# A change to a kernel

A Trainium2 kernel in Tile for eight cores. Each change is traced through the code before it is run; then its result is given, and at the end why.

## The inputs

From the reference program:

~~~python
D_MODEL = 1024
BATCH = 1
SEQ = 256
DEPTH = 2
HEAD_DIM = 64
N_Q_HEADS = 8
N_KV_HEADS = 2
GQA_GROUP = N_Q_HEADS // N_KV_HEADS
ATTN_WIDTH = N_Q_HEADS * HEAD_DIM
KV_WIDTH = N_KV_HEADS * HEAD_DIM
WINDOW = 128
BLOCK = 128
CONV_WIDTH = D_MODEL - ATTN_WIDTH
CONV_KERNEL = 31
IN_PROJ_WIDTH = ATTN_WIDTH + 2 * KV_WIDTH + 2 * CONV_WIDTH
D_FF_DENSE = 2816
N_EXPERTS = 8
TOP_K = 2
D_FF_EXPERT = 3584
N_DENSE = (DEPTH + 1) // 2
N_MOE = DEPTH // 2
NORM_EPS = 1e-6
kernel_name = "hybrid_swa_sink_conformer_moe"
_drawn_inputs = setup_float32
def setup_float32(seed: int = 0) -> dict:
    key = jax.random.key(0)
    ks = jax.random.split(key, 24)
    f32 = jnp.float32
    nrm = lambda k, shape, scale: jax.random.normal(k, shape, f32) * scale
    return {
        "x": nrm(ks[0], (BATCH, SEQ, D_MODEL), 1.0),
        "attn_norm_g": 1.0 + nrm(ks[1], (DEPTH, D_MODEL), 0.02),
        "w_in": nrm(ks[2], (DEPTH, D_MODEL, IN_PROJ_WIDTH), D_MODEL ** -0.5),
        "q_norm_g": 1.0 + nrm(ks[3], (DEPTH, HEAD_DIM), 0.02),
        "k_norm_g": 1.0 + nrm(ks[4], (DEPTH, HEAD_DIM), 0.02),
        "sinks": nrm(ks[5], (DEPTH, N_Q_HEADS), 0.5),
        "conv_w": nrm(ks[6], (DEPTH, CONV_KERNEL, CONV_WIDTH), CONV_KERNEL ** -0.5),
        "conv_b": nrm(ks[7], (DEPTH, CONV_WIDTH), 0.02),
        "conv_ln_g": 1.0 + nrm(ks[8], (DEPTH, CONV_WIDTH), 0.02),
        "conv_ln_b": nrm(ks[9], (DEPTH, CONV_WIDTH), 0.02),
        "w_out": nrm(ks[10], (DEPTH, D_MODEL, D_MODEL), D_MODEL ** -0.5),
        "ffn_norm_g": 1.0 + nrm(ks[11], (DEPTH, D_MODEL), 0.02),
        "dense_w_gate": nrm(ks[12], (N_DENSE, D_MODEL, D_FF_DENSE), D_MODEL ** -0.5),
        "dense_w_up": nrm(ks[13], (N_DENSE, D_MODEL, D_FF_DENSE), D_MODEL ** -0.5),
        "dense_w_down": nrm(ks[14], (N_DENSE, D_FF_DENSE, D_MODEL), D_FF_DENSE ** -0.5),
        "w_router": nrm(ks[15], (N_MOE, D_MODEL, N_EXPERTS), D_MODEL ** -0.5),
        "moe_w_gate": nrm(ks[16], (N_MOE, N_EXPERTS, D_MODEL, D_FF_EXPERT), D_MODEL ** -0.5),
        "moe_w_up": nrm(ks[17], (N_MOE, N_EXPERTS, D_MODEL, D_FF_EXPERT), D_MODEL ** -0.5),
        "moe_w_down": nrm(ks[18], (N_MOE, N_EXPERTS, D_FF_EXPERT, D_MODEL), D_FF_EXPERT ** -0.5),
    }
def setup_float32(seed=0):
    import zlib
    import numpy as np
    out = dict(_drawn_inputs(seed))
    spreads = {}
    factors = {'q_norm_g': 3.058, 'k_norm_g': 5.324, 'sinks': 2.879}
    for name, (base, spread) in spreads.items():
        noise = np.random.default_rng([zlib.crc32(name.encode()), seed]).standard_normal(out[name].shape)
        drawn = base * np.exp(spread * noise) if base else spread * noise
        out[name] = __import__('jax').numpy.asarray(drawn.astype(out[name].dtype))
    for name, factor in factors.items():
        out[name] = (out[name] * factor).astype(out[name].dtype)
    return out
def setup_inputs():
    return {k: jnp.asarray(v).astype(jnp.bfloat16) for k, v in setup_float32(0).items()}
~~~

## The kernel

This version passes the check below. Parts that the changes do not touch are left out, as marked.

~~~python
import numpy as np
from concourse import bass, mybir
F32 = mybir.dt.float32
F16 = mybir.dt.float16
BF16 = mybir.dt.bfloat16
U32 = mybir.dt.uint32
I32 = mybir.dt.int32
ACT = mybir.ActivationFunctionType
ALU = mybir.AluOpType
AX = mybir.AxisListType
ALL8 = ("core_a", "core_b", "hbm")
GROUPS = [list(range(8))]
P = 128
T = 256
KD = 8
FF = 352
FF_TILES = [(0, 128), (128, 128), (256, 96)]
NFE = 28
EPS = 1e-6
WINDOW = 4
WINDOW_LAST = 7
LAST_SPLIT = (0, 8, 16, 22, 26, 28)
WARM_START = 6
WARM = 4
def input_shard_spec():
    return {
        "sinks": (None, ALL8),
        "conv_w": (None, None, ALL8),
        "conv_b": (None, ALL8),
        "conv_ln_g": (None, ALL8),
        "conv_ln_b": (None, ALL8),
        "w_out": (None, None, ALL8),
        "ffn_norm_g": (None, ALL8),
        "dense_w_gate": (None, None, ALL8),
        "dense_w_up": (None, None, ALL8),
        "dense_w_down": (None, ALL8, None),
        "moe_w_gate": (None, ALL8, None, None),
        "moe_w_up": (None, ALL8, None, None),
        "moe_w_down": (None, ALL8, None, None),
    }
def _bf16(a):
    import ml_dtypes
    return a.astype(ml_dtypes.bfloat16)
def _core_table():
    tab = np.zeros((8, 128, 2), np.float32)
    for h in range(8):
        tab[h, :, 0] = 2.0 ** (-(h + 1))
        tab[h, :, 1] = h
    return tab
def kernel(tc, ins, outs):
    nc = tc.nc
    out = outs[0]
    pid = nc.partition_id()
    core_tab = nc.inline_tensor(_core_table(), name="core_tab")
    kv = pid // 4
    lo, hi = slice(0, 64), slice(64, 128)
    with (
        tc.sbuf_pool(name="cst", bufs=1) as cp,
        tc.sbuf_pool(name="moew", bufs=1) as wp,
        tc.psum_pool(name="ps", bufs=7) as pp,
        tc.psum_pool(name="warm", bufs=1) as wpp,
    ):
        def psum(shape, dt=F32, name="ps"):
            return pp.tile(shape, dt, tag="ps", name=name)
        def ct(shape, dt, name):
            return cp.tile(shape, dt, name=name)
        ident = ct([P, P], F32, "ident")
        ident16 = ct([P, P], F16, "ident16")
        cst = ct([P, 192], BF16, "cst")
        cst2 = ct([P, 384], BF16, "cst2")
        identb = cst[:, 0:128]
        stacked = cst[:, 128:192]
        tri = cst2[:, 0:128]
        iota256 = cst2[:, 128:384]
        ones_b = ct([P, P], BF16, "ones_b")
        ones_f = ct([P, 1], F32, "ones_f")
        xT = ct([P, T], F32, "xT")
        xtail = ct([P, 2, P], F32, "xtail")
        scat = ct([P, 2, T], BF16, "scat")
        xe = ct([P, KD, T], BF16, "xe")
        wr = ct([P, KD, 8], BF16, "wr")
        half_neg = ct([P, 4], F32, "half_neg")
        pwarm = wpp.tile([P, 512], F32, name="pwarm")
        n_i = ct([1, 3], I32, "n_i")
        wgate = wp.tile([P, KD, 3584], BF16, name="wgate")
        wup = wp.tile([P, KD, 3584], BF16, name="wup")
        lp_cm = tc.sbuf_pool(name="layers", bufs=1, side="right")
        lp = lp_cm.__enter__()
        zp_cm = tc.sbuf_pool(name="layer0", bufs=1)
        zp = zp_cm.__enter__()
        def lt(shape, dt, name, tag=None):
            return lp.tile(shape, dt, name=name, tag=tag or name)
        def zt(shape, dt, name, tag=None):
            return zp.tile(shape, dt, name=name, tag=tag or name)
        xb = [zt([P, 1024], BF16, f"xb{t}", f"z{t}") for t in range(2)]
        wmix = [zt([P, KD, 320], BF16, "wmix0"), lt([P, KD, 320], BF16, "wmix1")]
        wo = [zt([P, KD, 128], BF16, "wo0"), lt([P, KD, 128], BF16, "wo1")]
        dwg = zt([P, KD, FF], BF16, "dwg")
        dwu = zt([P, KD, FF], BF16, "dwu")
        dwd = zt([P, 3, 1024], BF16, "dwd")
        rows = lt([35, 128], BF16, "rows")
        rows_c = lt([16, 128], BF16, "rows_c")
        rows_g = lt([8, 128], BF16, "rows_g")
        hs = lt([P, 288], F16, "hs")
        g1_16 = lt([P, 1], BF16, "g1_16")
        convb = lt([1, 2, 64], BF16, "convb")
        sink16 = lt([P, 2], BF16, "sink16")
        per_core = lt([P, 2], F32, "per_core")
        band = lt([P, 256], BF16, "band")
        bias = lt([P, 256], BF16, "bias")
        engines = (
            mybir.EngineType.PE,
            mybir.EngineType.Activation,
            mybir.EngineType.DVE,
            mybir.EngineType.SP,
            mybir.EngineType.Pool,
        )
        order_cm = tc.manual_schedule(engines=set(engines))
        order_cm.__enter__()
        x_in = ins["x"][0].rearrange("(t p) d -> p t d", p=P)
        nc.vector.memset(rows_c[:], 0.0)
        nc.vector.memset(rows[:], 0.0)
        nc.gpsimd.memset(identb, 0.0)
        nc.gpsimd.affine_select(
            out=identb, in_=identb, pattern=[[-1, 128]], compare_op=ALU.not_equal, fill=1.0, base=0, channel_multiplier=1
        )
        nc.sync.dma_start(out=xb[0][:], in_=x_in[:, 0, :])
        nc.scalar.dma_start(out=xb[1][:], in_=x_in[:, 1, :])
        nc.scalar.dma_start(out=rows_g[:], in_=ins["attn_norm_g"][0].rearrange("(k p) -> k p", p=P))
        nc.vector.memset(ones_b[:], 1.0)
        nc.vector.memset(ones_f[:], 1.0)
        nc.vector.memset(half_neg[:], -0.5)
        nc.vector.memset(hs[:], 0.0)
        act_ready = lt([1, 1], F32, "act_ready")
        nc.scalar.activation(act_ready[:], half_neg[0:1, 0:1], ACT.Exp)
        def load_conv_w(eng, l, dst, o):
            eng.dma_start(out=dst[o : o + 15, :], in_=ins["conv_w"][l, 0:30].rearrange("(i two) c -> i (two c)", two=2))
            eng.dma_start(out=dst[o + 15 : o + 16, 0:64], in_=ins["conv_w"][l, 30:31])
        load_conv_w(nc.gpsimd, 0, rows_c, 0)
        nc.gpsimd.dma_start(out=convb[:], in_=ins["conv_b"].rearrange("(o l) c -> o l c", o=1))
        nc.gpsimd.dma_start(out=rows[11:13, 0:64], in_=ins["q_norm_g"][:, :])
        nc.gpsimd.dma_start(out=rows[13:15, 0:64], in_=ins["k_norm_g"][:, :])
        nc.gpsimd.dma_start(out=rows[15:17, 0:64], in_=ins["conv_ln_g"][:, :])
        nc.gpsimd.dma_start(out=rows[17:19, 0:64], in_=ins["conv_ln_b"][:, :])
        nc.gpsimd.dma_start(out=rows[9:11, :], in_=ins["ffn_norm_g"][:, :])
        load_conv_w(nc.gpsimd, 1, rows, 19)
        stream, queue = [], []
        data_dep = mybir.DependencyInfo(mybir.DependencyClass.Sync, mybir.DependencyReason.DATA)
        def feed(n, after=None, window=WINDOW):
            first = True
            while n > 0 and queue:
                dst, src, size = queue.pop(0)
                ld = nc.sync.dma_start(out=dst, in_=src)
                n -= size
                flying = 0
                for earlier, s in reversed(stream):
                    flying += s
                    if flying >= window:
                        tc.add_manual_dep(ld.ins, earlier.ins.name, data_dep, reason="bound the loads in flight")
                        break
                if first and after is not None:
                    tc.add_manual_dep(ld.ins, after.ins.name, data_dep, reason="leave the queues to the exchange")
                first = False
                stream.append((ld, size))
        def chunk(dst, src, size=1):
            queue.append((dst, src, size))
        def load_win(l, load):
            w = ins["w_in"][l].rearrange("(k p) c -> p k c", p=P)
            for c, src in (
                (0, pid * 64),
                (64, kv * 64 + 512),
                (128, kv * 64 + 640),
                (192, pid * 64 + 768),
                (256, pid * 64 + 1280),
            ):
                load(wmix[l][:, :, c : c + 64], w[:, :, bass.ds(src, 64)])
        def load_wo(l):
            chunk(wo[l][lo], ins["w_out"][l, 0:512].rearrange("(r p) c -> p r c", p=64))
            chunk(wo[l][hi], ins["w_out"][l, 512:1024].rearrange("(r p) c -> p r c", p=64))
        load_win(0, lambda dst, src: nc.sync.dma_start(out=dst, in_=src))
        chunk(per_core[:], core_tab[bass.ds(pid, 1)].rearrange("o p f -> (o p) f"), 0)
        load_wo(0)
        for k in range(0, KD, 4):
            for w, nm in ((dwg, "dense_w_gate"), (dwu, "dense_w_up")):
# ... lines 185 to 194 left out
        for c in range(7):
            s = slice(c * 512, (c + 1) * 512)
            step = 2 if c < 4 else 4
            for w, src in ((wgate, wg_src), (wup, wu_src)):
                for k in range(0, KD, step):
                    chunk(w[:, k : k + step, s], src[:, k : k + step, s], step // 2)
        def warm(n):
            for _ in range(n):
                nc.tensor.matmul(
                    pwarm[:], lhsT=ones_b[:], rhs=ones_b[:].unsqueeze(1).to_broadcast([P, 4, P]), start=True, stop=True
                )
        def rsqrt(dst, src, n):
            nc.gpsimd.tensor_tensor(out=dst, in0=src, in1=half_neg[:, 0:n], op=ALU.pow)
        xg = [lt([P, KD, P], F16, f"xg{t}") for t in range(2)]
        vx = lt([P, 2], F32, "vx")
        rs = ct([P, 2], F32, "rs")
        rsh = lt([P, 2], F32, "rsh")
        warm(WARM_START)
        vec_g = lt([P, 8], F32, "vec_g")
        pvg = psum([P, 8], BF16)
        nc.vector.tensor_copy(ident[:], identb)
        nc.vector.tensor_copy(ident16[:], identb)
        nc.vector.tensor_tensor(out=stacked, in0=identb[:, 0:64], in1=identb[:, 64:128], op=ALU.add)
        ss0 = lt([P, 2], F32, "ss0")
        junk = zt([P, 1024], F32, "junk", "junk")
        def square(t):
            nc.scalar.activation(junk[:], xb[t][:], ACT.Square, accum_out=ss0[:, t : t + 1])
# ... lines 222 to 232 left out
        g_ffn = [vecs[:, 9:10], vecs[:, 10:11]]
        def make_diag(l, taps, eng):
            eng.tensor_tensor(
                out=diag[l][:],
                in0=stacked.unsqueeze(1).to_broadcast([P, 16, 64]),
                in1=taps.unsqueeze(2).to_broadcast([P, 16, 64]),
                op=ALU.mult,
            )
        def first_stats():
            nc.vector.tensor_scalar(vx[:], ss0[:], 1.0 / 256, 4 * EPS, op0=ALU.mult, op1=ALU.add)
            rsqrt(rsh[:], vx[:], 2)
        for t in range(2):
            pxa, pxb = psum([P, 5, P], BF16), psum([P, 3, P], BF16)
            for k in range(KD):
                dst = pxa[:, k, :] if k < 5 else pxb[:, k - 5, :]
                nc.tensor.transpose(dst, xb[t][:, k * P : (k + 1) * P], identb)
            if t == 0:
                nc.tensor.transpose(pvg[:], rows_g[:], identb[0:8, 0:8])
                nc.vector.tensor_copy(vec_g[:], pvg[:])
            for k in range(5):
# ... lines 253 to 256 left out
        with nc.allow_non_contiguous_dma(reason="small vectors"):
            nc.gpsimd.dma_start(out=sink16[:], in_=ins["sinks"].rearrange("l o -> o l").to_broadcast([P, 2]))
            nc.gpsimd.dma_start(
                out=g1_16[:], in_=ins["attn_norm_g"][1, bass.ds(pid * 128, 128)].rearrange("(p o) -> p o", o=1)
            )
        pvc = psum([P, 16], BF16)
        nc.tensor.transpose(pvc[:], rows_c[:], identb[0:16, 0:16])
        nc.vector.tensor_copy(taps0[:], pvc[:])
        make_diag(0, taps0[:], nc.vector)
        def transpose_vectors():
            pvec = psum([P, 64], BF16)
            nc.tensor.transpose(pvec[:, 0:35], rows[:], identb[0:35, 0:35])
            return pvec
        def vectors(pvec):
            nc.vector.tensor_copy(sink[:], sink16[:])
            nc.vector.tensor_copy(vecs[:], pvec[:, 0:35])
            nc.vector.scalar_tensor_tensor(
                out=gqk[:], in0=vecs[lo, 11:13], scalar=0.125, in1=vecs[lo, 13:15], op0=ALU.mult, op1=ALU.mult
            )
            nc.vector.tensor_scalar(lnh[lo, :], vecs[lo, 15:19], 0.5, None, op0=ALU.mult)
        def own_transpose():
            pt = psum([P, T], BF16)
            for t in range(2):
                nc.tensor.transpose(pt[:, t * P : (t + 1) * P], xb[t][:, bass.ds(pid * 128, 128)], identb)
            return pt
        def own_scales():
            nc.vector.tensor_copy(g_att1_t[:], g1_16[:])
            nc.vector.tensor_copy(me[:], per_core[:, 1:2])
        tsl = [slice(0, P), slice(P, 2 * P)]
        def residual():
            pd = [psum([P, P]) for _ in range(2)]
            for t in range(2):
                nc.tensor.matmul(pd[t][:], lhsT=ident[:], rhs=xT[:, tsl[t]], start=True, stop=False)
            return pd
        def bcast(cc, dst, src, sem):
            return cc.remote_dma_broadcast_einops(dst, src, remote_sem=sem, repeat="R p f -> S p R f")
        def alltoall(cc, dst, src, sem):
            return cc.remote_dma_broadcast_einops(dst, src, remote_sem=sem, rearrange="R p S f -> S p R f")
        st_all = lt([P, KD, 2], F32, "st_all")
        def send_update(cc, sems, pd, accumulate, g, loads, first=None, pause=None, between=None, early_loads=False):
# ... lines 297 to 300 left out
            def square_sum(t):
                nc.tensor.matmul(pst[:, t : t + 1], lhsT=sq[:, tsl[t]], rhs=ones_f[:], start=True, stop=True)
            for t in range(2):
                accumulate(t)
# ... lines 305 to 315 left out
            if first is not None:
                warm(2)
            nc.vector.tensor_scalar(st_own[:], pst[:], 1.0 / 256, EPS / 2, op0=ALU.mult, op1=ALU.add)
            if early_loads:
                feed(loads, ready)
# ... lines 321 to 328 left out
        def take_stats():
            nc.vector.tensor_reduce(out=vx[:], in_=st_all[:].rearrange("p r t -> p t r"), axis=AX.X, op=ALU.add)
            rsqrt(rsh[:], vx[:], 2)
        def take_scale():
            nc.vector.tensor_scalar(rs[:], rsh[:], 2.0, None, op0=ALU.mult)
        def project_in(l, t, width, c0):
            pp_t = psum([P, width])
            for k in range(KD):
                nc.tensor.matmul(
                    pp_t[:],
                    lhsT=xg[t][:, k, :],
                    rhs=wmix[l][:, k, c0 : c0 + width],
                    start=k == 0,
                    stop=k == KD - 1,
                )
            return pp_t
        def mixer(l, g_next, loads_stats, loads, first=None, begun=()):
# ... lines 346 to 357 left out
            def square_qk(t):
                sq = lt([P, 128], F32, f"qsq{t}")
                nc.scalar.activation(sq[:], pqkv[t][:, 0:128], ACT.Square)
                return sq
            def sum_qk(t, sq):
                nc.vector.tensor_reduce(
                    out=ss[:, t, :], in_=sq[:].rearrange("p (a d) -> p a d", a=2), axis=AX.X, op=ALU.add
                )
            def sigmoid(t):
                th = lt([P, 64], F32, f"th{t}")
                nc.scalar.activation(th[:], pug[t][:, 64:128], ACT.Tanh, scale=rsh[:, t : t + 1])
                ths.append(th)
            def gated(t):
                us = lt([P, 64], F32, f"us{t}")
                nc.vector.scalar_tensor_tensor(
                    out=us[:], in0=ths[t][:], scalar=1.0, in1=pug[t][:, 0:64], op0=ALU.add, op1=ALU.mult
                )
                ht = lt([P, 2, 64], F16, f"ht{t}")
                nc.vector.tensor_scalar(
                    ht[:], us[:].unsqueeze(1).to_broadcast([P, 2, 64]), rsh[:, t : t + 1], None, op0=ALU.mult
                )
                hts.append(ht)
# ... lines 380 to 382 left out
            def transpose_gated(t):
                ph = [psum([P, P], F16) for _ in range(2)]
                for half in ph:
                    nc.tensor.transpose(half[:], hts[t][:].rearrange("p a c -> p (a c)"), ident16[:])
                nc.scalar.copy(hs[hi, 29 + t * P : 29 + (t + 1) * P], ph[1][hi, :])
                nc.vector.tensor_copy(hs[lo, 30 + t * P : 30 + (t + 1) * P], ph[0][lo, :])
            def convolve(t):
                pc = psum([P, 64])
                for i in range(16):
                    nc.tensor.matmul(
                        pc[:],
                        lhsT=hs[:, 2 * i + t * P : 2 * i + (t + 1) * P],
                        rhs=diag[l][:, i, :],
                        start=i == 0,
                        stop=False,
                    )
                nc.tensor.matmul(pc[:], lhsT=ones_b[0:1, :], rhs=convb[:, l, :], start=False, stop=True)
                pcs.append(pc)
            cat = [lt([P, KD, P], F16, f"cat{t}") for t in range(2)]
# ... lines 402 to 421 left out
            nc.vector.scalar_tensor_tensor(
# ... lines 423 to 426 left out
                op0=ALU.mult,
                op1=ALU.add,
            )
            rsqrt(rq[:].rearrange("p t a -> p (t a)"), ss[:].rearrange("p t a -> p (t a)"), 4)
            if l == 0:
                nc.gpsimd.iota(
                    band[:], pattern=[[1, 256]], base=-128, channel_multiplier=-1, allow_small_or_imprecise_dtypes=True
                )
                for pattern, base, cm, op in (([[-1, 256]], 128, 1, ALU.is_ge), ([[1, 256]], 0, -1, ALU.is_gt)):
                    nc.gpsimd.affine_select(
                        out=band[:], in_=band[:], pattern=pattern, compare_op=op, fill=-1e30, base=base, channel_multiplier=cm
                    )
# ... lines 439 to 488 left out
            for t in range(2):
                nc.tensor.matmul(psc[t][:], lhsT=identb, rhs=bias[:, 128 - 128 * t : 256], start=True, stop=False)
            nc.tensor.matmul(psc[0][:], lhsT=qT[:, 0:128], rhs=kT[:, 0:128], start=False, stop=True)
            nc.tensor.matmul(psc[1][:], lhsT=qT[:, 128:256], rhs=kT[:], start=False, stop=True)
            warm(3)
            mx = lt([P, 2], F32, "mx")
# ... lines 495 to 509 left out
            for t in range(2):
                nc.vector.bn_aggr(mv[:, t, :], cst_all[:, :, 6 * t : 6 * t + 6])
            nc.vector.tensor_scalar(ve[:], mv[:, :, 1], EPS, None, op0=ALU.add)
            rsqrt(cr[:], ve[:], 2)
            po = [psum([P, 64]) for _ in range(2)]
            def transpose_probs(t):
                ppt = psum([P, 128 + 128 * t], F16)
                for i in range(1 + t):
                    o = (t + i) * P
                    nc.tensor.transpose(ppt[:, i * P : (i + 1) * P], pr[:, o : o + P], ident16[:])
                if t == 0:
                    nc.vector.tensor_copy(pT[:, spans[t]], ppt[:])
                else:
                    nc.scalar.copy(pT[:, spans[t]], ppt[:])
            def weigh(t):
                for i in range(1 + t):
                    o = (t + i) * P
                    nc.tensor.matmul(po[t][:], lhsT=pT[:, o : o + P], rhs=v[:, i, :], start=i == 0, stop=i == t)
            def total_probs(t):
                u = slice(t, t + 1)
                nc.vector.tensor_tensor(out=sm[:, u], in0=sm[:, u], in1=se[:, u], op=ALU.add)
                nc.vector.reciprocal(sm[:, u], sm[:, u])
            pcv = [psum([64, T], F16) for _ in range(2)]
# ... lines 533 to 536 left out
            def attn_out(t):
                nc.vector.tensor_scalar(pre[t][:, 0:64], po[t][:], sm[:, t : t + 1], None, op0=ALU.mult)
                nc.tensor.transpose(pat[:, tsl[t]], pre[t][:, 0:64], ident16[:])
            def conv_norm(t):
                nc.vector.tensor_scalar(
                    pre[t][:, 64:128], cv[t][:], mv[:, t, 0:1], cr[:, t : t + 1], op0=ALU.subtract, op1=ALU.mult
                )
            def conv_out(t):
                for half in pcv:
                    nc.tensor.transpose(half[:, tsl[t]], pre[t][:, 64:128], ident16[:])
                nc.scalar.activation(
                    ct2[t][lo, :], pcv[0][:, tsl[t]], ACT.Tanh, scale=lnh[lo, l : l + 1], bias=lnh[lo, 2 + l : 3 + l]
                )
                nc.vector.tensor_scalar(
                    cy[t][lo, :], pcv[1][:, tsl[t]], lnh[lo, l : l + 1], lnh[lo, 2 + l : 3 + l], op0=ALU.mult, op1=ALU.add
                )
            def attn_copy(t):
                nc.scalar.copy(cat_own[t][lo, :], pat[:, tsl[t]])
            def gate(t):
                return nc.vector.scalar_tensor_tensor(
                    out=cat_own[t][hi, :], in0=ct2[t][lo, :], scalar=1.0, in1=cy[t][lo, :], op0=ALU.add, op1=ALU.mult
                )
            transpose_probs(0)
# ... lines 560 to 585 left out
            def project(t):
                for r in range(KD):
                    nc.tensor.matmul(pd[t][:], lhsT=wo[l][:, r, :], rhs=cat[t][:, r, :], start=False, stop=r == KD - 1)
# ... lines 589 to 601 left out
        def dense_up(t):
# ... lines 603 to 608 left out
            nc.scalar.activation(tg[:], pg[:], ACT.Tanh, scale=rsh[:, t : t + 1])
            nc.vector.scalar_tensor_tensor(out=tg[:], in0=tg[:], scalar=1.0, in1=pg[:], op0=ALU.add, op1=ALU.mult)
            nc.vector.scalar_tensor_tensor(
                out=hm[:], in0=tg[:], scalar=rs2[:, t : t + 1], in1=pu[:], op0=ALU.mult, op1=ALU.mult
            )
            return hm
        def dense_transpose(t, hm):
            pht = [psum([P, 2, P], F16), psum([96, P], F16)]
            for i, (o, n) in enumerate(FF_TILES):
                dst = pht[0][:, i, :] if i < 2 else pht[1][:]
                nc.tensor.transpose(dst, hm[:, o : o + n], ident16[:])
            nc.scalar.copy(hT[:, 0:2, tsl[t]], pht[0][:])
            nc.vector.tensor_copy(hT[0:96, 2, tsl[t]], pht[1][:])
        def dense_down(t, m):
            py = psum([P, 4, P])
            for j in range(4):
                for i, (o, n) in enumerate(FF_TILES):
                    nc.tensor.matmul(
                        py[:, j, :],
                        lhsT=dwd[0:n, i, (m + j) * P : (m + j + 1) * P],
                        rhs=hT[0:n, i, tsl[t]],
                        start=i == 0,
                        stop=i == 2,
                    )
            return py
        def keep_part(t, m, py):
            if m == 0:
                return nc.vector.tensor_copy(part[t][:, m : m + 4, :], py[:])
            return nc.scalar.copy(part[t][:, m : m + 4, :], py[:])
        make_diag(1, vecs[:, 19:35], nc.gpsimd)
        nc.gpsimd.affine_select(
            out=tri, in_=ones_b[:], pattern=[[1, 128]], compare_op=ALU.is_gt, fill=0.0, base=0, channel_multiplier=-1
        )
        nc.gpsimd.iota(
            iota256, pattern=[[1, 256]], base=0, channel_multiplier=0, allow_small_or_imprecise_dtypes=True
        )
        hm0 = dense_up(0)
# ... lines 646 to 648 left out
        ) as cc:
            sems = cc.sems
            dense_transpose(0, hm0)
            py = dense_down(0, 0)
            dense_transpose(1, hm1)
            keep_part(0, 0, py)
            keep_part(0, 4, dense_down(0, 4))
            incs = [alltoall(cc, recv[0][:], part[0][:], sems[0])]
            ready = keep_part(1, 0, dense_down(1, 0))
            feed(3, ready)
            keep_part(1, 4, dense_down(1, 4))
            incs.append(alltoall(cc, recv[1][:], part[1][:], sems[1]))
            pd = residual()
            for t in range(2):
                cc.wait_inc(sems[t], incs[t], acquire=[recv[t][:]])
            def total(t):
                for c in range(KD):
                    nc.tensor.matmul(pd[t][:], lhsT=ident16[:], rhs=recv[t][:, c, :], start=False, stop=c == KD - 1)
            def router_weights():
                pwr = psum([P, 8, KD], BF16)
                for e in range(8):
                    nc.tensor.transpose(pwr[:, e, :], wr8[:].rearrange("k (p e) -> k e p", e=8)[:, e, :], identb[0:8, 0:8])
                nc.vector.tensor_copy(wr[:], pwr[:].rearrange("p e k -> p k e"))
                warm(3)
            begun = []
            send_update(
                cc, sems[2:], pd, total, g_att1, 7,
                pause=router_weights, between=lambda: begun.append(project_in(1, 0, 192, 0)),
            )
        zp_cm.__exit__(None, None, None)
        la_cm = tc.sbuf_pool(name="late_a", bufs=1, reuse_waits="tile")
        la = la_cm.__enter__()
        wdown_a = la.tile([P, NFE, 512], BF16, name="wdown_a")
        for c in range(2):
            s = slice(c * 256, (c + 1) * 256)
            for k in range(0, NFE, 7):
                chunk(wdown_a[:, k : k + 7, s], wd_src[:, k : k + 7, s], 2)
        mv = ct([P, 2, 8], F32, "mv")
        mi = lt([P, 2, 8], U32, "mi")
        sel = ct([P, 2, 2], F32, "sel")
        mask = lt([P, 2], F32, "mask")
        mask16 = lt([P, 2], BF16, "mask16")
        xtok = [lt([P, 1024], F16, f"xtok{t}") for t in range(2)]
        pxs = []
        def route(t):
            plg = psum([P, 8])
            for k in range(KD):
                nc.tensor.matmul(plg[:], lhsT=xg[t][:, k, :], rhs=wr[:, k, :], start=k == 0, stop=k == KD - 1)
            nc.vector.max_with_indices(mv[:, t, :], mi[:, t, :], plg[:])
            for c in range(2):
                px = psum([P, 512], F16)
                for k in range(4):
                    nc.tensor.transpose(px[:, k * P : (k + 1) * P], xg[t][:, 4 * c + k, :], ident16[:])
                s = slice(c * 512, (c + 1) * 512)
                if t == 1:
                    pxs.append(px)
                elif c == 1:
                    nc.vector.tensor_copy(xtok[t][:, s], px[:])
                else:
                    nc.scalar.copy(xtok[t][:, s], px[:])
        mixer(1, g_ffn[1], 9, 100, lambda: route(0), begun)
        take_stats()
        route(1)
        nc.vector.tensor_scalar(sel[:], mi[:, :, 0:2], me[:], None, op0=ALU.is_equal)
        nc.vector.tensor_tensor(out=mask16[:], in0=sel[:, :, 0], in1=sel[:, :, 1], op=ALU.add)
        take_scale()
        nc.vector.tensor_copy(mask[:], mask16[:])
        nc.vector.tensor_scalar(xtok[0][:], xtok[0][:], rs[:, 0:1], None, op0=ALU.mult)
        for c in range(2):
            nc.scalar.mul(xtok[1][:, c * 512 : (c + 1) * 512], pxs[c][:], rs[:, 1:2])
        ppos = psum([P, 3])
        for t in range(2):
            nc.tensor.matmul(ppos[0:1, 2:3], lhsT=mask16[:, t : t + 1], rhs=ones_b[:, 0:1], start=t == 0, stop=t == 1)
        nc.tensor.matmul(ppos[:, 0:1], lhsT=tri, rhs=mask16[:, 0:1], start=True, stop=True)
        nc.tensor.matmul(ppos[:, 1:2], lhsT=tri, rhs=mask16[:, 1:2], start=True, stop=False)
        nc.tensor.matmul(ppos[:, 1:2], lhsT=ones_b[:], rhs=mask16[:, 0:1], start=False, stop=True)
        warm(5)
        nc.vector.tensor_scalar(n_i[:, 0:1], ppos[0:1, 2:3], 1.0, None, op0=ALU.max)
        pos = ct([P, 2], F32, "pos")
        nc.vector.tensor_copy(pos[:], ppos[:, 0:2])
        over = ct([1, 2], F32, "over")
        nc.vector.tensor_scalar(over[:, 0:1], ppos[0:1, 2:3], 128.5, 127.0, op0=ALU.is_gt, op1=ALU.mult)
        nc.vector.tensor_scalar(over[:, 1:2], ppos[0:1, 2:3], -8.0, 768.0, op0=ALU.mult, op1=ALU.add)
        smat = lt([P, 2, T], BF16, "smat")
        wmat = ct([P, 2, T], BF16, "wmat")
        for t in range(2):
            nc.vector.tensor_scalar(
                smat[:, t, :], iota256, pos[:, t : t + 1], mask[:, t : t + 1], op0=ALU.is_equal, op1=ALU.mult
            )
        def extent(eng, i=0, most=T):
            reg = eng.shape_register(i)
            eng.move_shape([reg], [[(1, eng.value_load(n_i[0:1, i : i + 1], min_val=1, max_val=most))]])
            return reg
        n_pe, n_act, n_dve = extent(nc.tensor), extent(nc.scalar), extent(nc.vector)
        for k in range(KD):
            pe = psum([P, T])
            for t in range(2):
                nc.tensor.matmul(
                    pe[:].shape_from_register(n_pe),
                    lhsT=xtok[t][:, k * P : (k + 1) * P],
                    rhs=smat[:, t, :].shape_from_register(n_pe),
                    start=t == 0,
                    stop=t == 1,
                )
            if k % 2 == 0:
                nc.vector.tensor_copy(xe[:, k, :].shape_from_register(n_dve), pe[:].shape_from_register(n_dve))
            else:
                nc.scalar.activation(xe[:, k, :].shape_from_register(n_act), pe[:].shape_from_register(n_act), ACT.Copy)
        dl = ct([P, 2], F32, "dl")
        nc.vector.tensor_scalar(n_i[:, 1:2], over[:, 0:1], 1.0, None, op0=ALU.add)
        nc.vector.tensor_scalar(n_i[:, 2:3], over[:, 1:2], 1.0, 512.0, op0=ALU.max, op1=ALU.min)
        def combine_weights():
            w01 = ct([P, 2, 2], F32, "w01")
            comb = ct([P, 2], F32, "comb")
            nc.vector.tensor_scalar(w01[:, :, 0], dl[:], 1.0, None, op0=ALU.add)
            nc.vector.reciprocal(w01[:, :, 0], w01[:, :, 0])
            nc.vector.tensor_tensor(out=w01[:, :, 1], in0=dl[:], in1=w01[:, :, 0], op=ALU.mult)
            nc.vector.tensor_tensor(out=w01[:], in0=w01[:], in1=sel[:], op=ALU.mult)
            nc.vector.tensor_reduce(out=comb[:], in_=w01[:], axis=AX.X, op=ALU.add)
            for t in range(2):
                nc.vector.tensor_scalar(
                    wmat[:, t, :], iota256, pos[:, t : t + 1], comb[:, t : t + 1], op0=ALU.is_equal, op1=ALU.mult
                )
        def combine_transposes():
            pxt = psum([P, 2, P])
            for t in range(2):
                nc.tensor.transpose(pxt[:, t, :], xT[:, t * P : (t + 1) * P], ident[:])
            nc.vector.tensor_copy(xtail[:], pxt[:])
            for s in range(2):
                pw = psum([P, T], BF16)
                for t in range(2):
                    nc.tensor.transpose(pw[:, t * P : (t + 1) * P], wmat[:, t, s * P : (s + 1) * P], identb)
                nc.vector.tensor_copy(scat[:, s, :], pw[:])
        nc.vector.tensor_tensor(out=dl[:], in0=mv[:, :, 1], in1=mv[:, :, 0], op=ALU.subtract)
        nc.vector.tensor_tensor(out=dl[:], in0=dl[:], in1=rs[:], op=ALU.mult)
        nc.scalar.activation(dl[:], dl[:], ACT.Exp)
        silu_ready = ct([P, 2], F32, "silu_ready")
        nc.scalar.activation(silu_ready[:], dl[:], ACT.Silu)
        feed(100, window=WINDOW_LAST)
        lp_cm.__exit__(None, None, None)
        with tc.sbuf_pool(name="late", bufs=1, side="right", reuse_waits="tile") as mp:
            parts = [mp.tile([P, KD, P], BF16, name=f"part1{t}") for t in range(2)]
            recvs = [mp.tile([P, KD, P], BF16, name=f"recv1{t}") for t in range(2)]
            wdown_b = mp.tile([P, NFE, 512], BF16, name="wdown_b")
            for c in range(2):
                s = slice(c * 256, (c + 1) * 256)
                for k0, k1 in zip(LAST_SPLIT[:-1], LAST_SPLIT[1:]):
                    chunk(
                        wdown_b[:, k0:k1, s], wd_src[:, k0:k1, 512 + c * 256 : 512 + (c + 1) * 256], 2
                    )
            feed(100, window=WINDOW_LAST)
            hid = mp.tile([P, NFE, T], BF16, name="hid")
            sls = [mp.tile([P, T], F32, name=f"sl{i}") for i in range(2)]
            uls = [mp.tile([P, T], F32, name=f"ul{i}") for i in range(2)]
            yTs = [mp.tile([P, T], BF16, name=f"yT{i}") for i in range(2)]
            yts = [mp.tile([P, 2, P], BF16, name=f"yt{i}") for i in range(2)]
            for i in range(2):
                nc.gpsimd.memset(yts[i][:], 0.0)
                nc.gpsimd.memset(sls[i][:], 0.0)
                nc.gpsimd.memset(uls[i][:], 0.0)
                nc.gpsimd.memset(yTs[i][:], 0.0)
            for f in range(NFE):
                if f == 5:
                    combine_weights()
                if f == 12:
                    combine_transposes()
                if f == 16:
                    m_pe, m_act = (extent(eng, 1, P) for eng in (nc.tensor, nc.scalar))
                    w_pe = extent(nc.tensor, 2, 512)
                pg = psum([P, 2, T])
                for j, w in enumerate((wgate, wup)):
                    for k in range(KD):
                        nc.tensor.matmul(
                            pg[:, j, :].shape_from_register(n_pe),
                            lhsT=w[:, k, f * P : (f + 1) * P],
                            rhs=xe[:, k, :].shape_from_register(n_pe),
                            start=k == 0,
                            stop=k == KD - 1,
                        )
                sl = sls[f % 2]
                nc.scalar.activation(
                    sl[:].shape_from_register(n_act), pg[:, 0, :].shape_from_register(n_act), ACT.Silu
                )
                ul = uls[f % 2]
                nc.vector.tensor_copy(ul[:].shape_from_register(n_dve), pg[:, 1, :].shape_from_register(n_dve))
                nc.vector.tensor_tensor(out=hid[:, f, :], in0=sl[:], in1=ul[:], op=ALU.mult)
            def scatter(m, py):
                yT = yTs[m % 2]
                nc.vector.tensor_copy(yT[:].shape_from_register(n_dve), py[:].shape_from_register(n_dve))
                yield
                pyt = psum([P, 2, P], BF16)
                nc.tensor.transpose(pyt[:, 0, :], yT[:, 0:P], identb)
                nc.tensor.matmul(
                    pyt[:, 1, :].shape_from_register(m_pe),
                    lhsT=yT[:, P:T],
                    rhs=identb.shape_from_register(m_pe),
                    is_transpose=True,
                )
                yt = yts[m % 2]
                nc.scalar.copy(yt[:, 0, :], pyt[:, 0, :])
                nc.scalar.activation(
                    yt[:, 1, :].shape_from_register(m_act), pyt[:, 1, :].shape_from_register(m_act), ACT.Copy
                )
                yield
                pz = [psum([P, P]) for _ in range(2)]
                for t in range(2):
                    nc.tensor.matmul(pz[t][:], lhsT=scat[:, 0, tsl[t]], rhs=yt[:, 0, :], start=True, stop=False)
                    nc.tensor.matmul(
                        pz[t][:].shape_from_register(m_pe),
                        lhsT=scat[:, 1, tsl[t]],
                        rhs=yt[:, 1, :].shape_from_register(m_pe),
                        start=False,
                        stop=True,
                    )
                nc.vector.tensor_copy(parts[0][:, m, :], pz[0][:])
                nc.scalar.copy(parts[1][:, m, :], pz[1][:])
                yield
            def down(py, m, f):
                wd = wdown_a if m < 4 else wdown_b
                nc.tensor.matmul(
                    py[:].shape_from_register(n_pe),
                    lhsT=wd[:, f, m % 4 * P : (m % 4 + 1) * P],
                    rhs=hid[:, f, :].shape_from_register(n_pe),
                    start=f == 0,
                    stop=f == NFE - 1,
                )
            def warm_light():
                nc.tensor.matmul(
                    pwarm[:].shape_from_register(w_pe),
                    lhsT=ones_b[:],
                    rhs=wgate[:, KD - 1, 0:512].shape_from_register(w_pe),
                    start=True,
                    stop=True,
                )
            pending = None
            for m in range(KD - 2):
                py = psum([P, T])
                for f in range(NFE):
                    down(py, m, f)
                    if pending is not None and f in (9, 19):
                        next(pending)
                        if m > 3:
                            warm_light()
                pending = scatter(m, py)
                next(pending)
            last = [(m, psum([P, T])) for m in (KD - 2, KD - 1)]
            for f0, f1 in zip(LAST_SPLIT[:-1], LAST_SPLIT[1:]):
                for m, py in last:
                    for f in range(f0, f1):
                        down(py, m, f)
                warm_light()
                if f0 < 16:
                    next(pending)
            nc.vector.tensor_copy(yTs[0][:].shape_from_register(n_dve), last[0][1][:].shape_from_register(n_dve))
            nc.scalar.activation(
                yTs[1][:].shape_from_register(n_act), last[1][1][:].shape_from_register(n_act), ACT.Copy
            )
            pyt = [psum([P, 2, P], BF16) for _ in range(2)]
            for i in range(2):
                nc.tensor.transpose(pyt[0][:, i, :], yTs[i][:, 0:P], identb)
            for i in range(2):
                nc.tensor.matmul(
                    pyt[1][:, i, :].shape_from_register(m_pe),
                    lhsT=yTs[i][:, P:T],
                    rhs=identb.shape_from_register(m_pe),
                    is_transpose=True,
                )
            ytl = mp.tile([P, 2, P], BF16, name="ytl")
            nc.vector.tensor_copy(ytl[:], pyt[0][:])
            for i in range(2):
                nc.scalar.activation(
                    yts[i][:, 1, :].shape_from_register(m_act), pyt[1][:, i, :].shape_from_register(m_act), ACT.Copy
                )
            warm(1)
            for t in range(2):
                pz = [psum([P, P]) for _ in range(2)]
                for i in range(2):
                    nc.tensor.matmul(pz[i][:], lhsT=scat[:, 0, tsl[t]], rhs=ytl[:, i, :], start=True, stop=False)
                    nc.tensor.matmul(
                        pz[i][:].shape_from_register(m_pe),
                        lhsT=scat[:, 1, tsl[t]],
                        rhs=yts[i][:, 1, :].shape_from_register(m_pe),
                        start=False,
                        stop=True,
                    )
                nc.vector.tensor_copy(parts[t][:, KD - 2, :], pz[0][:])
                nc.scalar.copy(parts[t][:, KD - 1, :], pz[1][:])
            pas = [psum([P, P]) for _ in range(2)]
            fin = mp.tile([P, 2, P], BF16, name="fin")
            for t in range(2):
                nc.tensor.matmul(pas[t][:], lhsT=ident[:], rhs=xtail[:, t, :], start=True, stop=False)
            warm(3)
            every = [wgate[:, t, 0:1024] for t in range(2)]
            with tc.collective(replica_groups=GROUPS, shared_outs=[r[:] for r in recvs] + every, sems=4) as cc:
                sems = cc.sems
                incs = [alltoall(cc, recvs[t][:], parts[t][:], sems[t]) for t in range(2)]
                for t in range(2):
                    cc.wait_inc(sems[t], incs[t], acquire=[recvs[t][:]])
                for t in range(2):
                    for c in range(KD):
                        nc.tensor.matmul(
                            pas[t][:], lhsT=identb, rhs=recvs[t][:, c, :], start=False, stop=c == KD - 1
                        )
                    nc.vector.tensor_copy(fin[:, t, :], pas[t][:])
                    incs.append(
                        bcast(cc, every[t].rearrange("p (r f) -> p r f", r=KD), fin[:, t, :], sems[2 + t])
                    )
                for t in range(2):
                    cc.wait_inc(sems[2 + t], incs[2 + t], acquire=[every[t]])
                    nc.sync.dma_start(out=out[0, t * P : (t + 1) * P, :], in_=every[t])
            order_cm.__exit__(None, None, None)
        la_cm.__exit__(None, None, None)
~~~

## The check

Each version is built for the chip and then run in the instruction-level simulator with its race detector on. The run must end, and the outputs must be finite and agree with the reference within bounds. A version can fail by a data race, a semaphore race, a deadlock, NaN or inf, wrong values, a read of memory that it has not written, or a refusal by the build. The simulator fills memory that was never written with NaN and refuses most reads of bytes that still belong to an earlier tile. Tile gives a tile its slot at its first write; tiles of one tag take their slots in the order in which the code first writes them, while other ready work may be reordered; a deadlock over slots is found when the kernel is built.

## Change 1, to the kernel above

~~~diff
--- before.py
+++ after.py
@@ -81,7 +81,7 @@
         wr = ct([P, KD, 8], BF16, "wr")
         half_neg = ct([P, 4], F32, "half_neg")
         pwarm = wpp.tile([P, 512], F32, name="pwarm")
-        n_i = ct([1, 3], I32, "n_i")
+        n_i = ct([1, 4], I32, "n_i")
         wgate = wp.tile([P, KD, 3584], BF16, name="wgate")
         wup = wp.tile([P, KD, 3584], BF16, name="wup")
         lp_cm = tc.sbuf_pool(name="layers", bufs=1, side="right")
@@ -756,6 +756,7 @@
                 nc.scalar.activation(xe[:, k, :].shape_from_register(n_act), pe[:].shape_from_register(n_act), ACT.Copy)
         dl = ct([P, 2], F32, "dl")
         nc.vector.tensor_scalar(n_i[:, 1:2], over[:, 0:1], 1.0, None, op0=ALU.add)
+        nc.vector.tensor_scalar(n_i[:, 3:4], over[:, 0:1], 255.0 / 127.0, 1.0, op0=ALU.mult, op1=ALU.add)
         nc.vector.tensor_scalar(n_i[:, 2:3], over[:, 1:2], 1.0, 512.0, op0=ALU.max, op1=ALU.min)
         def combine_weights():
             w01 = ct([P, 2, 2], F32, "w01")
@@ -802,6 +803,8 @@
             uls = [mp.tile([P, T], F32, name=f"ul{i}") for i in range(2)]
             yTs = [mp.tile([P, T], BF16, name=f"yT{i}") for i in range(2)]
             yts = [mp.tile([P, 2, P], BF16, name=f"yt{i}") for i in range(2)]
+            yth = mp.tile([P, 2, P], BF16, name="yth")
+            nc.gpsimd.memset(yth[:], 0.0)
             for i in range(2):
                 nc.gpsimd.memset(yts[i][:], 0.0)
                 nc.gpsimd.memset(sls[i][:], 0.0)
@@ -815,6 +818,7 @@
                 if f == 16:
                     m_pe, m_act = (extent(eng, 1, P) for eng in (nc.tensor, nc.scalar))
                     w_pe = extent(nc.tensor, 2, 512)
+                    q_pe, q_act = (extent(eng, 3, T) for eng in (nc.tensor, nc.scalar))
                 pg = psum([P, 2, T])
                 for j, w in enumerate((wgate, wup)):
                     for k in range(KD):
@@ -891,34 +895,30 @@
                             warm_light()
                 pending = scatter(m, py)
                 next(pending)
-            last = [(m, psum([P, T])) for m in (KD - 2, KD - 1)]
+            wd_last = wdown_b[:, :, 256:512]
+            pyl = [psum([P, T]) for _ in range(2)]
             for f0, f1 in zip(LAST_SPLIT[:-1], LAST_SPLIT[1:]):
-                for m, py in last:
-                    for f in range(f0, f1):
-                        down(py, m, f)
-                warm_light()
+                for f in range(f0, f1):
+                    nc.tensor.matmul(
+                        pyl[0][:], lhsT=hid[:, f, 0:P], rhs=wd_last[:, f, :], start=f == 0, stop=f == NFE - 1
+                    )
+                    nc.tensor.matmul(
+                        pyl[1][:].shape_from_register(q_pe),
+                        lhsT=hid[:, f, P:T],
+                        rhs=wd_last[:, f, :].shape_from_register(q_pe),
+                        start=f == 0,
+                        stop=f == NFE - 1,
+                    )
                 if f0 < 16:
                     next(pending)
-            nc.vector.tensor_copy(yTs[0][:].shape_from_register(n_dve), last[0][1][:].shape_from_register(n_dve))
+            ytl = mp.tile([P, 2, P], BF16, name="ytl")
+            for i in range(2):
+                nc.vector.tensor_copy(ytl[:, i, :], pyl[0][:, i * P : (i + 1) * P])
             nc.scalar.activation(
-                yTs[1][:].shape_from_register(n_act), last[1][1][:].shape_from_register(n_act), ACT.Copy
+                yth[:].rearrange("p a d -> p (a d)").shape_from_register(q_act),
+                pyl[1][:].shape_from_register(q_act),
+                ACT.Copy,
             )
-            pyt = [psum([P, 2, P], BF16) for _ in range(2)]
-            for i in range(2):
-                nc.tensor.transpose(pyt[0][:, i, :], yTs[i][:, 0:P], identb)
-            for i in range(2):
-                nc.tensor.matmul(
-                    pyt[1][:, i, :].shape_from_register(m_pe),
-                    lhsT=yTs[i][:, P:T],
-                    rhs=identb.shape_from_register(m_pe),
-                    is_transpose=True,
-                )
-            ytl = mp.tile([P, 2, P], BF16, name="ytl")
-            nc.vector.tensor_copy(ytl[:], pyt[0][:])
-            for i in range(2):
-                nc.scalar.activation(
-                    yts[i][:, 1, :].shape_from_register(m_act), pyt[1][:, i, :].shape_from_register(m_act), ACT.Copy
-                )
             warm(1)
             for t in range(2):
                 pz = [psum([P, P]) for _ in range(2)]
@@ -927,7 +927,7 @@
                     nc.tensor.matmul(
                         pz[i][:].shape_from_register(m_pe),
                         lhsT=scat[:, 1, tsl[t]],
-                        rhs=yts[i][:, 1, :].shape_from_register(m_pe),
+                        rhs=yth[:, i, :].shape_from_register(m_pe),
                         start=False,
                         stop=True,
                     )
~~~

### Trace

1. Hunks in order.
 - `n_i` grows from [1, 3] to [1, 4] I32 (12 to 16 bytes, pool `cst`).
 - A VectorE `tensor_scalar` writes `n_i[:, 3:4]` from `over[:, 0:1]`.
 - Tile `yth` [P, 2, P] BF16 joins pool `late`, with a GpSimd memset.
 - `q_pe, q_act` load `n_i[0:1, 3:4]` into shape register 3 on TensorE and ScalarE at f == 16.
 - The `last` pair becomes `pyl`, two [P, T] F32 tiles of tag `ps`. The operands swap: `hid` is stationary and `wd_last` moving. The loop's `warm_light()` goes.
 - Copies from `pyl` to `ytl` (VectorE) and `yth` (ScalarE) replace the yT copies, the four transposes and their evacuations.
 - The final scatter reads `yth[:, i, :]` instead of `yts[i][:, 1, :]`.

2. Is the extent exact? `over[:, 0:1]` is 127 or 0. 255/127 is 2 + 2^-7 + 2^-14 + 2^-21 + 2^-28 and so on. Rounded to fp32 (spacing 2^-22 in this range) it stops at 2^-21. Times 127 this is 255 - 2^-21, and fp32 spacing there is 2^-16, so it rounds to 255; plus 1 gives 256. Fused, 256 - 2^-21 rounds to 256 as well. The other case gives 1. Both lie in `min_val=1, max_val=T`, and truncation cannot turn 256 into 255. Closed by arithmetic.

3. Who writes `n_i[:, 3:4]` before the load? The VectorE line stands beside that of `n_i[:, 1:2]`, before `feed(100, window=WINDOW_LAST)` and the f loop. The loads come at f == 16, and Tile tracks the dependency on the tile. Register index 3 follows 0, 1 and 2 on TensorE; ScalarE uses 0, 1 and 3. The Trainium skill does not say how many shape registers an engine has, so this item stays slightly open.

4. Do the swapped matmuls compute the same product? A matmul gives lhsT.T @ rhs. `hid[:, f, 0:P]` is [128 hidden, 128 slots] and `wd_last[:, f, :]` is [128 hidden, 256 features], so the output is [128 slots, 256 features]. Formerly m = 6 used columns `m % 4 * P` = 256:384 and m = 7 used 384:512; `wdown_b[:, :, 256:512]` is exactly both. Trips: f = 0 starts, f = 13 (in the 8..16 chunk) accumulates, f = 27 stops. The chunks of c = 1 split k by the same `LAST_SPLIT`, so each f's weights have a load to wait for.

5. Are all stationary columns of `hid` written? `nc.vector.tensor_tensor(out=hid[:, f, :], in0=sl[:], in1=ul[:], op=ALU.mult)` covers all 256 columns. `sls` and `uls` are memset, so columns past n hold 0 times 0. Neither NaN nor unwritten bytes enter. With n at most 128, `hid[:, f, P:T]` is all zero and `pyl[1]` column 0 is zero.

6. PSUM: each `pyl` tile is 1 KiB per partition and is padded to one bank. The two groups interleave at start f = 0, but in different banks, so neither `first_mm` clears the other's bits. In the loop, `next(pending)` at f0 = 0 adds one `pyt` and at f0 = 8 two `pz`; with two `pyl` that is five of seven slots. `py` of m = 5 was evacuated by the first `next(pending)`. Afterwards the removed `pyt` pair lowers demand; the four later `pz` and two `pas` take slots released by finished copies. No cycle appears.

7. The copies. `ytl[:, i, :]` from `pyl[0][:, i*P:(i+1)*P]` is [slot, feature], the layout formerly obtained by transpose. `yth` viewed as "p (a d)" is contiguous, 256 wide. With q = 256 all is written; with q = 1 only element 0 is, and the rest is zero by `nc.gpsimd.memset(yth[:], 0.0)`. The reader takes `m_pe` = 128 or 1 columns per i, all initialised. VectorE and ScalarE read different banks, and GpSimd touches only SBUF. Values agree with the former path.

8. Space: `yth` adds 512 bytes per partition, and `ytl` existed before, so the live set in `late` is summed.
 - `late`: parts 4096, recvs 4096, wdown_b 28672, hid 14336, sls 2048, uls 2048, yTs 1024, yts 1024, ytl 512, fin 512: 58368. With `yth`: 58880.
 - `late_a`: 28 × 512 × 2 = 28672.
 - `moew`: 2 × 8 × 3584 × 2 = 114688.

9. `cst`, with tiles padded to 32 bytes per partition: ident 512, ident16 256, cst 384, cst2 768, ones_b 256, ones_f 32, xT 1024, xtail 1024, scat 1024, xe 4096, wr 128, half_neg 32, n_i 32, rs 32, mv 64, sel 32, pos 32, over 32, wmat 1024, dl 32, silu_ready 32, w01 32, comb 32. Sum: 10912. The growth of `n_i` vanishes in its padding. Left-out lines could only add to this.

10. Total: 114688 + 28672 + 58880 + 10912 = 213152. The Trainium skill's page on SBUF gives 224 KiB active less 16 KiB of descriptor scratch, about 208 KiB, or 212992. Before the change the sum is 212640, which fits with 352 bytes to spare, in agreement with the passing kernel. Afterwards it is 160 bytes too much. Are all four pools live together? `la_cm.__exit__` comes after the `late` block, and `cst` and `moew` enclose both. `layers` and `layer0` have exited, so nothing else can give way.

11. How firm is the figure? Without padding of the small tiles, `cst` would be 10676 and the total 212916, very close to the limit of about 208 KiB. The finding thus rests on a narrow margin against a limit of about 208 KiB; any unlisted `cst` tile makes it firmer.

12. Remaining place: `warm_light` is still called for m = 4 and 5, so `w_pe` is used, and its removal from the last loop drops no value. `yTs` and `yts` remain allocated for `scatter`, so the rewrite gives back no SBUF.

13. Weighing: arithmetic, initialisation, banks and slots all close. The one fault is `yth`, 512 new bytes against 352 free, which would be met at the build's allocation before anything runs. The forecast is a build refusal for lack of SBUF space, with some doubt from the narrow margin.

Verdict before the run: the build refuses it (chance of passing: 30 in 100).

### Result

The version was refused by the build.

~~~text
ValueError: Not enough space for pool "late" with 57.5 kb per partition, max_allocated=0 in MemoryType.SB. There was 57.1875 kb per partition left
Pool allocated at kernel.py:905
~~~

## Trying a fix

Step 10's overrun stands: pool "late" asks 57.5 kb, its 58880 bytes with `yth`, but 57.1875 kb (58560 bytes) are left, 320 short. The repair must return 320 bytes; `ytl` can take the 512 of `yts[0]`, last read by the scatter of m = 4.

~~~diff
--- before.py
+++ after.py
@@ -912,5 +912,5 @@
                 if f0 < 16:
                     next(pending)
-            ytl = mp.tile([P, 2, P], BF16, name="ytl")
+            ytl = yts[0]
             for i in range(2):
                 nc.vector.tensor_copy(ytl[:, i, :], pyl[0][:, i * P : (i + 1) * P])
~~~

Pool "late" returns to 58368 bytes against 58560 left. `yts[0]` has the same shape and dtype, both halves are rewritten in full by the `ytl` copies, and the scatter of m = 5 uses `yts[1]`. Tile orders the copies after the m = 4 reads. `yth` keeps its zeros. The remaining risk is a fault that the refusal hid, such as shape register 3 or the register-shaped view of `yth`; it weighs little. Chance of passing: 85 in 100.

The patched version passed the check.

The run confirms that the patched version builds and passes the check; it was not run on a chip. The patch cures the fault: it returns 512 bytes and keeps the whole change. It gives up only the separate slot of `ytl`, whose copies now also wait for the last reads of `yts[0]`. `yth` could take `yts[0]` instead, if it were zeroed after those reads.

## Why change 1 failed

The deciding rule, that a pool must fit in what the open pools leave, comes from the message. Before the change `late` was 58368 bytes and fitted with 192 to spare; the growth of `n_i` vanishes in its padding, so the line `yth = mp.tile([P, 2, P], BF16, name="yth")` alone brings the overrun. Pools `cst`, `moew` and `late_a` stay open around `late` and give nothing back.

On a chip. The build refuses this version, so no program exists and nothing reaches a chip.

The trace in hindsight. The forecast was right. Steps 8 to 10 decided it.

Step 10 is false in "with 352 bytes to spare" and "160 bytes too much": the message gives 192 and 320. With the 212992 limit that step uses, 11072 bytes would be held outside `moew` and `late_a`, 160 above the 10912 of step 9, which adds printed lines only. Step 13 repeats "352 free"; it is 192. Where the 160 bytes lie is not printed.

The result settles the doubt of step 11. The pass of the patched version settles that of step 3: it keeps register index 3 on TensorE and ScalarE, and the build accepts it.

To carry over. When a change adds a tile to a pool in a nearly full SBUF, add up in bytes every pool open at that point and check whether the rewrite really frees an older tile; treat the sum as a lower bound where some allocations are not printed.
